# A change to a kernel

A Trainium2 kernel in Tile for eight cores. Each change is traced through the code before it is run; then its result is given, and at the end why.

## The reference

~~~python
import math
import jax, jax.numpy as jnp
from jax import lax
import numpy as np
D_MODEL = 1024
BATCH = 1
SEQ = 1024
DEPTH = 1
GRID_W = 64
N_HEADS_A = 8
HEAD_DIM = 64
W_ATTN = N_HEADS_A * HEAD_DIM
WIN_H = 8
WIN_W = 16
N_BLOCKS_B = 8
BLOCK_W = 64
W_LRU = N_BLOCKS_B * BLOCK_W
CONV_W = 4
C_LRU = 8.0
SPLITS = (W_ATTN, W_ATTN, W_ATTN, W_ATTN, W_LRU, W_LRU, D_MODEL, D_MODEL)
D_IN = sum(SPLITS)
ALPHA = (2 * DEPTH) ** 0.25
BETA = (8 * DEPTH) ** -0.25
LN_EPS = 1e-5
kernel_name = "hybrid_natten_rglru_deepnorm_encoder"
def layer_norm(x, g, b):
    xf = x.astype(jnp.float32)
    mu = jnp.mean(xf, axis=-1, keepdims=True)
    var = jnp.mean(jnp.square(xf - mu), axis=-1, keepdims=True)
    y = (xf - mu) * lax.rsqrt(var + LN_EPS)
    return (y * g.astype(jnp.float32) + b.astype(jnp.float32)).astype(x.dtype)
def neighbourhood_attention(q, k, v, rpb):
    B, S, H, Dh = q.shape
    rows = S // GRID_W
    kh = min(WIN_H, rows)
    r = jnp.arange(rows)
    c = jnp.arange(GRID_W)
    rs = jnp.clip(r - kh // 2, 0, rows - kh)
    cs = jnp.clip(c - WIN_W // 2, 0, GRID_W - WIN_W)
    key_r = rs[:, None] + jnp.arange(kh)[None, :]
    key_c = cs[:, None] + jnp.arange(WIN_W)[None, :]
    dr = key_r - r[:, None] + (WIN_H - 1)
    dc = key_c - c[:, None] + (WIN_W - 1)
    n_keys = kh * WIN_W
    scale = Dh ** -0.5
    q_rows = (q * scale).reshape(B, rows, GRID_W, H, Dh).transpose(1, 0, 2, 3, 4)
    def row_fn(args):
        q_row, kr, drr = args
        idx = (kr[None, :, None] * GRID_W + key_c[:, None, :]).reshape(GRID_W, n_keys)
        k_g = k[:, idx]
        v_g = v[:, idx]
        bias = rpb[:, drr[:, None, None], dc[None, :, :]]
        bias = bias.transpose(0, 2, 1, 3).reshape(H, GRID_W, n_keys).astype(jnp.float32)
        s = jnp.einsum('bqhd,bqnhd->bhqn', q_row, k_g).astype(jnp.float32) + bias[None]
        p = jax.nn.softmax(s, axis=-1).astype(v.dtype)
        return jnp.einsum('bhqn,bqnhd->bqhd', p, v_g)
    o = lax.map(row_fn, (q_rows, key_r, dr))
    return o.transpose(1, 0, 2, 3, 4).reshape(B, S, H * Dh)
def centred_depthwise_conv(u, w, b):
    S = u.shape[1]
    left = CONV_W // 2
    up = jnp.pad(u, ((0, 0), (left, CONV_W - 1 - left), (0, 0)))
    out = sum(up[:, j:j + S] * w[j] for j in range(CONV_W))
    return out + b
def _lin_combine(e1, e2):
    a1, b1 = e1
    a2, b2 = e2
    return a1 * a2, a2 * b1 + b2
def rg_lru(x, w_gate, b_gate, lam, reverse):
    B, S, W = x.shape
    xb = x.reshape(B, S, N_BLOCKS_B, BLOCK_W)
    g = jnp.einsum('bsnd,gnde->gbsne', xb, w_gate) + b_gate[:, None, None]
    g = jax.nn.sigmoid(g.astype(jnp.float32)).reshape(2, B, S, W)
    r_gate, i_gate = g[0], g[1]
    log_a = -C_LRU * jax.nn.softplus(-lam.astype(jnp.float32)) * r_gate
    a = jnp.exp(log_a)
    mult = jnp.sqrt(-jnp.expm1(2.0 * log_a))
    first = S - 1 if reverse else 0
    pos = jnp.arange(S)[None, :, None]
    mult = jnp.where(pos == first, 1.0, mult)
    bx = mult * i_gate * x.astype(jnp.float32)
    _, h = lax.associative_scan(_lin_combine, (a, bx), axis=1, reverse=reverse)
    return h.astype(x.dtype)
def hybrid_layer(x, w_in, rpb, conv_w, conv_b, gate_w, gate_b, lam, w_ba, w_bb, b_merge, w_out, ln_g, ln_b):
    B, S, D = x.shape
    proj = x @ w_in
    offs = list(np.cumsum(SPLITS)[:-1])
    q, k, v, z_a, u, z_b, g_a, g_b = jnp.split(proj, offs, axis=-1)
    hs = (B, S, N_HEADS_A, HEAD_DIM)
    attn = neighbourhood_attention(q.reshape(hs), k.reshape(hs), v.reshape(hs), rpb)
    y_a = attn * jax.nn.silu(z_a)
    u = centred_depthwise_conv(u, conv_w, conv_b)
    h = rg_lru(u, gate_w[0], gate_b[0], lam[0], False) + rg_lru(u, gate_w[1], gate_b[1], lam[1], True)
    y_b = h * jax.nn.silu(z_b)
    m = jax.nn.sigmoid(g_a + b_merge[0]) * (y_a @ w_ba) + jax.nn.sigmoid(g_b + b_merge[1]) * (y_b @ w_bb)
    out = m @ w_out
    return layer_norm(ALPHA * x + out, ln_g, ln_b)
def setup_float32(seed: int = 0) -> dict:
    key = jax.random.key(0)
    ks = jax.random.split(key, 16)
    f32 = jnp.float32
    D = D_MODEL
    x = jax.random.normal(ks[0], (BATCH, SEQ, D), f32)
    emb_ln_g = 1.0 + 0.01 * jax.random.normal(ks[1], (D,), f32)
    emb_ln_b = 0.01 * jax.random.normal(ks[2], (D,), f32)
    w_in = jax.random.normal(ks[3], (DEPTH, D, D_IN), f32) * D ** -0.5
    rpb = 0.1 * jax.random.normal(ks[4], (DEPTH, N_HEADS_A, 2 * WIN_H - 1, 2 * WIN_W - 1), f32)
    conv_w = jax.random.normal(ks[5], (DEPTH, CONV_W, W_LRU), f32) * CONV_W ** -0.5
    conv_b = 0.01 * jax.random.normal(ks[6], (DEPTH, W_LRU), f32)
    lru_gate_w = jax.random.normal(ks[7], (DEPTH, 2, 2, N_BLOCKS_B, BLOCK_W, BLOCK_W), f32) * BLOCK_W ** -0.5
    lru_gate_b = 0.01 * jax.random.normal(ks[8], (DEPTH, 2, 2, N_BLOCKS_B, BLOCK_W), f32)
    a_c = jax.random.uniform(ks[9], (DEPTH, 2, W_LRU), f32, 0.9, 0.999)
    a_base = a_c ** (1.0 / C_LRU)
    lru_lambda = jnp.log(a_base) - jnp.log1p(-a_base)
    w_branch_attn = jax.random.normal(ks[10], (DEPTH, W_ATTN, D), f32) * (W_ATTN ** -0.5) * BETA
    w_branch_lru = jax.random.normal(ks[11], (DEPTH, W_LRU, D), f32) * (W_LRU ** -0.5) * BETA
    b_merge = 0.01 * jax.random.normal(ks[12], (DEPTH, 2, D), f32)
    w_out = jax.random.normal(ks[13], (DEPTH, D, D), f32) * (D ** -0.5) * BETA
    ln_g = 1.0 + 0.01 * jax.random.normal(ks[14], (DEPTH, D), f32)
    ln_b = 0.01 * jax.random.normal(ks[15], (DEPTH, D), f32)
    return {"x": x, "emb_ln_g": emb_ln_g, "emb_ln_b": emb_ln_b, "w_in": w_in, "rpb": rpb,
            "conv_w": conv_w, "conv_b": conv_b, "lru_gate_w": lru_gate_w, "lru_gate_b": lru_gate_b,
            "lru_lambda": lru_lambda, "w_branch_attn": w_branch_attn, "w_branch_lru": w_branch_lru,
            "b_merge": b_merge, "w_out": w_out, "ln_g": ln_g, "ln_b": ln_b}
def reference_float32(x, emb_ln_g, emb_ln_b, w_in, rpb, conv_w, conv_b, lru_gate_w, lru_gate_b, lru_lambda,
              w_branch_attn, w_branch_lru, b_merge, w_out, ln_g, ln_b):
    h = layer_norm(x, emb_ln_g, emb_ln_b)
    for l in range(DEPTH):
        h = hybrid_layer(h, w_in[l], rpb[l], conv_w[l], conv_b[l], lru_gate_w[l], lru_gate_b[l],
                         lru_lambda[l], w_branch_attn[l], w_branch_lru[l], b_merge[l], w_out[l],
                         ln_g[l], ln_b[l])
    return h
_drawn_inputs = setup_float32
def setup_float32(seed=0):
    import zlib
    import numpy as np
    out = dict(_drawn_inputs(seed))
    spreads = {}
    factors = {'emb_ln_g': 5.257,
     'emb_ln_b': 4.091,
     'rpb': 8.0,
     'conv_b': 5.943,
     'lru_gate_b': 64.0,
     'w_branch_attn': 3.997,
     'b_merge': 35.963,
     'ln_g': 33.115,
     'ln_b': 32.956}
    for name, (base, spread) in spreads.items():
        noise = np.random.default_rng([zlib.crc32(name.encode()), seed]).standard_normal(out[name].shape)
        drawn = base * np.exp(spread * noise) if base else spread * noise
        out[name] = __import__('jax').numpy.asarray(drawn.astype(out[name].dtype))
    for name, factor in factors.items():
        out[name] = (out[name] * factor).astype(out[name].dtype)
    return out
def setup_inputs():
    return {k: jnp.asarray(v).astype(jnp.bfloat16) for k, v in setup_float32(0).items()}
def reference(**inputs):
    out = reference_float32(**{k: v.astype(jnp.float32) for k, v in inputs.items()})
    return jax.tree.map(lambda v: v.astype(jnp.bfloat16), out)
~~~

## The kernel

This version passes the check below.

~~~python
import contextlib
import math
import ml_dtypes
import numpy as np
import concourse.bass as bass
import concourse.tile as tile
from concourse import mybir
from concourse.replica_groups import get_cc_xor_peer_info
F32 = mybir.dt.float32
BF = mybir.dt.bfloat16
ACT = mybir.ActivationFunctionType
OP = mybir.AluOpType
AX = mybir.AxisListType
ALPHA = 2.0 ** 0.25
EPS = 1e-5
BIG = -(2.0 ** 20)
S8 = ("core_a", "core_b", "hbm")
GROUPS = [list(range(8))]
def input_shard_spec():
    return {
        "x": (None, S8, None),
        "rpb": (None, S8, None, None),
        "conv_w": (None, None, S8),
        "conv_b": (None, S8),
        "lru_gate_w": (None, None, None, S8, None, None),
        "lru_gate_b": (None, None, None, S8, None),
        "lru_lambda": (None, None, S8),
    }
def _mask_tables():
    rows, cols = 16, 64
    rs = np.clip(np.arange(rows) - 4, 0, 8)
    cs = np.clip(np.arange(cols) - 8, 0, 48)
    q = np.zeros((64, rows, cols), np.float32)
    k = np.zeros((64, rows, cols), np.float32)
    for a in range(9):
        q[a] = (rs == a)[:, None]
        kr = np.arange(rows)
        k[a] = np.where((kr >= a) & (kr < a + 8), 0.0, BIG)[:, None]
    for a in range(49):
        q[9 + a] = (cs == a)[None, :]
        kc = np.arange(cols)
        k[9 + a] = np.where((kc >= a) & (kc < a + 16), 0.0, BIG)[None, :]
    q = q.reshape(64, 2, 8, 4, 16)[:, :, ::-1, :, ::-1].transpose(0, 1, 3, 2, 4)
    return np.ascontiguousarray(q.reshape(64, 1024)).astype(ml_dtypes.bfloat16), k.reshape(64, 1024).astype(ml_dtypes.bfloat16)
def _route(arm, r, xor):
    p = get_cc_xor_peer_info(arm.logical, xor)
    return r ^ xor, p.peer_pid, p.peer_routing_id, p.peer_dma_mask
def _split_masks(routes, counts=None):
    counts = counts or [2] * len(routes)
    far = [i for i, t in enumerate(routes) if t[3] != 0xFFFF]
    near = [i for i, t in enumerate(routes) if t[3] == 0xFFFF]
    used = 0
    masks = [0] * len(routes)
    for i in far + near:
        n = 0
        for e in range(16):
            if n < counts[i] and (routes[i][3] >> e) & 1 and not (used >> e) & 1:
                masks[i] |= 1 << e
                used |= 1 << e
                n += 1
        assert n == counts[i]
    return masks
def _ap(t, offset, dims):
    return bass.AP(t, offset, dims)
def kernel(tc, ins, outs):
    nc = tc.nc
    out = outs[0]
    x = ins["x"]
    w_in = ins["w_in"]
    ET = mybir.EngineType
    def hd(a):
        return a.tensor if isinstance(a, bass.AP) else a
    qm_np, km_np = _mask_tables()
    bf = ml_dtypes.bfloat16
    ident_d = nc.inline_tensor(np.eye(128).astype(bf), name="ident_c")
    qm_d = nc.inline_tensor(qm_np, name="qmask_c")
    km_d = nc.inline_tensor(km_np, name="kmask_c")
    pid = {}
    with contextlib.ExitStack() as es:
        cp = es.enter_context(tc.sbuf_pool(name="const", bufs=1))
        wk = es.enter_context(tc.sbuf_pool(name="work", bufs=2))
        wk4 = es.enter_context(tc.sbuf_pool(name="work4", bufs=4))
        pm = es.enter_context(tc.psum_pool(name="pmm", bufs=4))
        pt = es.enter_context(tc.psum_pool(name="ptr", bufs=3))
        pv = es.enter_context(tc.psum_pool(name="ppv", bufs=1))
        dp = es.enter_context(tc.tile_pool(name="dram", bufs=1, space=bass.MemoryType.DRAM))
        es.enter_context(tc.manual_schedule(engines={ET.PE, ET.Activation, ET.SP, ET.DVE, ET.Pool}))
        def T(name, shape, dt=BF):
            return cp.tile(shape, dt, name=name)
        wr = T("wr", [128, 3, 8, 128])
        BASES = [2560, 2048, 512, 1024, 0, 1536]
        ident2 = T("ident2", [128, 128])
        ident = ident2[:, :]
        vecs = T("vecs", [32, 128])
        def wslice(j):
            nc.sync.dma_start(wr[:, j // 2, :, 64 * (j % 2):64 * (j % 2) + 64], w_in[0].rearrange("(k p) c -> p k c", p=128)[:, :, bass.ds(pid["sp"] * 64 + BASES[j], 64)])
        xo = T("xo", [128, 1024])
        PAD = 160
        rpad = dp.tile([1, PAD * 2 + 465], BF, name="rpad")
        rph = ins["rpb"][0, 0].rearrange("a b -> (a b)").unsqueeze(0)
        rt = rpad[:, :]
        hT = [T(f"hT{kk}", [128, 8, 2, 128]) for kk in range(4)]
        hx = es.enter_context(contextlib.ExitStack())
        cc = hx.enter_context(tc.collective(replica_groups=GROUPS, shared_outs=[h[:] for h in hT], sems=8))
        for c, q in ((0, nc.sync), (1, nc.scalar)):
            q.dma_start(xo[:, c * 512:(c + 1) * 512], x[0, :, c * 512:(c + 1) * 512])
        nc.scalar.dma_start(ident2[:], ident_d[:, :])
        nc.sync.dma_start(vecs[0:8, :], ins["emb_ln_g"][:].rearrange("(k p) -> k p", p=128))
        nc.gpsimd.dma_start(vecs[8:16, :], ins["emb_ln_b"][:].rearrange("(k p) -> k p", p=128))
        nc.gpsimd.dma_start(vecs[16:32, :], ins["b_merge"][0].rearrange("t (k p) -> (t k) p", p=128))
        pid["sp"] = nc.sync.partition_id()
        for j in range(4):
            wslice(j)
        gb = T("gb", [128, 2])
        cw = T("cw", [128, 4])
        lam = T("lam", [128, 1])
        cb = T("cb", [128, 1])
        nc.sync.dma_start(rpad[:, PAD:PAD + 465], rph)
        nc.sync.dma_start(_ap(rt.tensor, rt.offset + 0, [[PAD + 465, 2], [1, PAD]]), _ap(rph.tensor, rph.offset, [[0, 2], [1, PAD]]))
        for d in range(2):
            nc.sync.dma_start(cw[64 * d:64 * d + 64], _ap(hd(ins["conv_w"]), 0, [[1, 64], [64, 4]]), allow_slow_non_contiguous=True)
        nc.sync.dma_start(lam[:], ins["lru_lambda"][0].rearrange("a c -> (a c)").unsqueeze(1))
        nc.sync.dma_start(cb[:], _ap(hd(ins["conv_b"]), 0, [[0, 2], [1, 64], [1, 1]]), allow_slow_non_contiguous=True)
        for d in range(2):
            nc.sync.dma_start(gb[64 * d:64 * d + 64], _ap(hd(ins["lru_gate_b"]), 128 * d, [[1, 64], [64, 2]]), allow_slow_non_contiguous=True)
        warm = T("warm", [128, 512])
        nc.vector.memset(warm[:], 0.0)
        epsc = T("epsc", [128, 4], F32)
        for c, val in enumerate((EPS, EPS / (ALPHA * ALPHA), 1e-30, math.log(0.125 / ALPHA))):
            nc.vector.memset(epsc[:, c:c + 1], val)
        u2 = T("u2", [128, 1027])
        nc.gpsimd.memset(u2[:, 0:2], 0.0)
        nc.gpsimd.memset(u2[:, 1024:1027], 0.0)
        gw = T("gw", [128, 2, 128])
        nc.gpsimd.memset(gw[:], 0.0)
        nc.scalar.preload_act_table_set("natural_log_exp_and_others")
        qT = T("qT", [128, 1024])
        kT = T("kT", [128, 1024])
        def warmup(n):
            ps = pm.tile([128, 512], F32, name="mm")
            for _ in range(n):
                nc.tensor.matmul(ps[:], warm[:, 0:128], warm[:], start=True, stop=True)
        warmup(10)
        vT = T("vT", [128, 32], F32)
        hb = T("hb", [128, 16], F32)
        def vec_prep():
            vps = pm.tile([128, 32], BF, name="mm")
            nc.tensor.transpose(vps[:], vecs[:], ident[0:32, 0:32])
            nc.vector.tensor_copy(vT[:], vps[:])
            nc.vector.tensor_scalar(hb[:], vps[:, 16:32], 0.5, None, OP.mult)
        mvs = T("mvs", [128, 2], F32)
        rstd = T("rstd", [128, 1], F32)
        st1 = T("st1", [128, 2, 6], F32)
        ho = T("ho", [128, 8, 128])
        dn = T("dn", [128, 4, 128])
        ones = T("ones", [128, 128])
        nc.vector.memset(ones[:], 1.0)
        HS = [slice(0, 512), slice(512, 1024)]
        def own_stats():
            for c in range(2):
                nc.vector.bn_stats(st1[:, c, :], xo[:, HS[c]])
            nc.vector.bn_aggr(mvs[:], st1[:].rearrange("p a b -> p (a b)"))
            nc.scalar.activation(rstd[:], mvs[:, 1:2], ACT.Ln, bias=epsc[:, 0:1])
            nc.scalar.activation(rstd[:], rstd[:], ACT.Exp, scale=-0.5)
            nmr1 = T("nmr1", [128, 1], F32)
            nc.vector.scalar_tensor_tensor(nmr1[:], mvs[:, 0:1], -1.0, rstd[:], OP.mult, OP.mult)
            nc.vector.tensor_scalar(dn[:, 0, :], ident, rstd[:], None, OP.mult)
            nc.scalar.activation(dn[:, 2, :], ident, ACT.Copy, scale=nmr1[:])
            nc.vector.scalar_tensor_tensor(dn[:, 1, :], ident, rstd[:], dn[:, 0, :], OP.mult, OP.subtract)
            nc.vector.scalar_tensor_tensor(dn[:, 3, :], ident, nmr1[:], dn[:, 2, :], OP.mult, OP.subtract)
        def own_tr():
            tps = [pl.tile([128, 128], F32, name=nm) for pl, nm in ((pt, "tr"), (pt, "tr"), (pt, "tr"), (pv, "pv"), (pm, "mm"), (pm, "mm"), (pm, "mm"), (pm, "mm"))]
            for kk, ts in ((0, (0, 1)), (1, (0, 1)), (0, (2, 3)), (1, (2, 3)), (2, range(4)), (3, range(4))):
                for t in ts:
                    for k in (2 * kk, 2 * kk + 1):
                        nc.tensor.matmul(tps[k][:], xo[:, k * 128:(k + 1) * 128] if t < 2 else ones[:], dn[:, t, :], start=(t == 0), stop=(t == 3))
            return tps
        def own_ev(tps, kk):
            for k in (2 * kk, 2 * kk + 1):
                src = tps[k][:]
                if k % 2:
                    nc.scalar.activation(ho[:, k, :], src, ACT.Identity, scale=vT[:, k:k + 1], bias=vT[:, 8 + k:9 + k])
                else:
                    nc.vector.tensor_scalar(ho[:, k, :], src, vT[:, k:k + 1], vT[:, 8 + k:9 + k], OP.mult, OP.add)
        def h_send(cc):
            for arm in tc.SwitchCoreId([ET.Pool], n=128):
                r = arm.logical % 8
                own = [_route(arm, r, xr) for xr in (1, 2, 4, 6)]
                own_masks = _split_masks(own, [4, 4, 4, 4])
                pair = [own[0]] * 3
                pair_masks = _split_masks(pair, [5, 5, 5])
                def first(kk):
                    cc.remote_dma_fused([
                        bass.RemoteDMATransfer(dma_engine_mask=m, src=ho[:, 2 * kk:2 * kk + 2, :],
                                               dst=bass.Dst(hT[kk][:, r, :, :], rid=rid, pnc=pnc, write_sem=cc.sems[kk if i >= 1 else 4 + kk].sem))
                        for i, ((_, pnc, rid, _), m) in enumerate(zip(own, own_masks))])
                def second(kk):
                    cc.wait_inc(cc.sems[kk], 12, acquire=[hT[kk][:, r ^ xr, :, :] for xr in (2, 4, 6)])
                    cc.remote_dma_fused([
                        bass.RemoteDMATransfer(dma_engine_mask=m, src=hT[kk][:, r ^ xr, :, :],
                                               dst=bass.Dst(hT[kk][:, r ^ xr, :, :], rid=p[2], pnc=p[1], write_sem=cc.sems[4 + kk].sem))
                        for xr, p, m in zip((2, 4, 6), pair, pair_masks)])
                first(0)
                first(1)
                second(0)
                first(2)
                second(1)
                first(3)
                second(2)
                second(3)
        def proj(hf, c, ps=None, ks=range(8)):
            if ps is None:
                ps = pm.tile([128, 512], F32, name="mm")
            for k in ks:
                nc.tensor.matmul(ps[:].rearrange("p (r c) -> p r c", c=128), wr[:, c, k, :], hT[k // 2][:, 4 * hf:4 * hf + 4, k % 2, :], start=(k == 0), stop=(k == 7))
            return ps
        K0 = [0, 8, 24, 40]
        W = [24, 32, 32, 24]
        szb = T("szb", [64, 1024])
        sza = T("sza", [128, 1024])
        vN = T("vN", [128, 1024])
        vTt = T("vTt", [128, 4, 512])
        def ev_u2(ps, hf):
            nc.vector.tensor_copy(u2[0:64, 2 + hf * 512:2 + hf * 512 + 512], ps[64:128, :])
            nc.scalar.activation(u2[64:128, 1 + hf * 512:1 + hf * 512 + 512], ps[64:128, :], ACT.Copy)
        def silu_b1(ps, hf):
            nc.scalar.activation(szb[:, HS[hf]], ps[0:64, :], ACT.Tanh, scale=0.5)
        def silu_b2(ps, hf):
            sl = HS[hf]
            nc.vector.scalar_tensor_tensor(szb[:, sl], szb[:, sl], 1.0, ps[0:64, :], OP.add, OP.mult)
        def ev_k(ps, hf):
            nc.vector.tensor_scalar(kT[0:64, HS[hf]], ps[0:64, :], 0.125, None, OP.mult)
        def ev_v(ps, hf):
            nc.vector.tensor_scalar(vN[64:128, HS[hf]], ps[64:128, :], 0.25 / ALPHA, None, OP.mult)
            vn3 = vN[:, :].rearrange("p (r c) -> p r c", c=64)
            for g in range(4):
                nc.gpsimd.tensor_copy(vTt[64:128, g, 8 * W[g] * hf:8 * W[g] * (hf + 1)].rearrange("p (r c) -> p r c", c=W[g]), vn3[64:128, 8 * hf:8 * hf + 8, K0[g]:K0[g] + W[g]])
        def ev_q(ps, hf):
            src = ps[0:64, :].rearrange("p (r g c) -> p r g c", g=4, c=16)[:, ::-1, :, ::-1]
            dst = qT[0:64, HS[hf]].rearrange("p (g r c) -> p r g c", g=4, c=16)
            nc.vector.tensor_copy(dst, src)
        def silu_a1(ps, hf):
            nc.scalar.activation(sza[64:128, HS[hf]], ps[64:128, :], ACT.Tanh, scale=0.5)
        def silu_a2(ps, hf):
            sl = HS[hf]
            nc.vector.scalar_tensor_tensor(sza[64:128, sl], sza[64:128, sl], 1.0, ps[64:128, :], OP.add, OP.mult)
        lsm = T("lsm", [128, 6], F32)
        gbh = T("gbh", [128, 2], F32)
        cbf = T("cbf", [128, 1], F32)
        dg = T("dg", [128, 2, 2, 64])
        def lru_consts_act():
            nc.scalar.activation(lsm[:, 0:1], lam[:], ACT.Abs)
            nc.scalar.activation(lsm[:, 1:2], lsm[:, 0:1], ACT.Exp, scale=-1.0)
            nc.scalar.activation(lsm[:, 2:3], lsm[:, 1:2], ACT.Ln, bias=1.0)
        def lru_consts():
            nc.vector.tensor_scalar(lsm[:, 3:4], lam[:], -1.0, 0.0, OP.mult, OP.max)
            nc.vector.tensor_tensor(lsm[:, 3:4], lsm[:, 3:4], lsm[:, 2:3], OP.add)
            nc.vector.tensor_scalar(lsm[:, 4:5], lsm[:, 3:4], -4.0, None, OP.mult)
            nc.vector.tensor_scalar(lsm[:, 5:6], lsm[:, 3:4], 4.0, None, OP.mult)
            nc.vector.tensor_scalar(gbh[:], gb[:], 0.5, None, OP.mult)
            nc.vector.tensor_copy(cbf[:], cb[:])
        def lru_dg():
            for d in range(2):
                bc = [64, 2, 2, 64]
                nc.gpsimd.tensor_tensor(dg[64 * d:64 * d + 64], ident[64 * d:64 * d + 64, 64 * d:64 * d + 64].unsqueeze(1).unsqueeze(1).broadcast_to(bc),
                                        cw[64 * d:64 * d + 64, d:4:2].unsqueeze(2).unsqueeze(3).broadcast_to(bc), OP.mult)
        uc = T("uc", [128, 1024])
        tr_ = T("th_r", [128, 1024])
        ti = T("th_i", [128, 1024], F32)
        la = T("la", [128, 1024], F32)
        lq = T("lq", [128, 1024], F32)
        lm = T("lm", [128, 1024], F32)
        hh = T("hh", [128, 1024])
        hl = T("hl", [128, 1], F32)
        def lru_conv():
            pss = []
            for hf in range(2):
                ps = pt.tile([128, 512], F32, name="tr")
                for j in range(2):
                    nc.tensor.matmul(ps[:], dg[:, j, :, :].rearrange("p a b -> p (a b)"), u2[:, hf * 512 + 2 * j:hf * 512 + 2 * j + 512], start=(j == 0), stop=(j == 1))
                pss.append(ps)
            nc.scalar.activation(uc[0:64, HS[0]], pss[0][0:64, :], ACT.Identity, bias=cbf[0:64, :])
            nc.scalar.activation(uc[64:128, HS[0]], pss[1][64:128, ::-1], ACT.Identity, bias=cbf[64:128, :])
            nc.vector.tensor_scalar(uc[64:128, HS[1]], pss[0][64:128, ::-1], cbf[64:128, :], None, OP.add)
            nc.vector.tensor_scalar(uc[0:64, HS[1]], pss[1][0:64, :], cbf[0:64, :], None, OP.add)
        def lru_gate(c, g, dst):
            ps = pt.tile([128, 512], F32, name="tr")
            nc.tensor.matmul(ps[:], gw[:, g, :], uc[:, HS[c]], start=True, stop=True)
            nc.scalar.activation(dst[:, HS[c]], ps[:], ACT.Tanh, scale=0.5, bias=gbh[:, g:g + 1])
        def lru_la(c):
            sl = HS[c]
            nc.scalar.activation(la[:, sl], tr_[:, sl], ACT.Exp, scale=lsm[:, 4:5], bias=lsm[:, 4:5])
            nc.gpsimd.tensor_tensor(lm[:, sl], la[:, sl], la[:, sl], OP.mult)
        def lru_lq(c):
            sl = HS[c]
            nc.scalar.activation(lq[:, sl], tr_[:, sl], ACT.Tanh, scale=lsm[:, 5:6], bias=lsm[:, 5:6])
            nc.gpsimd.tensor_tensor(lm[:, sl], lm[:, sl], lq[:, sl], OP.mult)
            nc.gpsimd.tensor_tensor(lm[:, sl], lm[:, sl], lq[:, sl], OP.add)
        def lru_i(c):
            sl = HS[c]
            nc.vector.scalar_tensor_tensor(ti[:, sl], ti[:, sl], 1.0, uc[:, sl], OP.add, OP.mult)
        def lru_ln(c):
            sl = HS[c]
            nc.scalar.activation(lm[:, sl], lm[:, sl], ACT.Ln, bias=epsc[:, 2:3])
        def lru_sq(c):
            sl = HS[c]
            nc.scalar.activation(lm[:, sl], lm[:, sl], ACT.Exp, scale=0.5, bias=epsc[:, 3:4])
        def lru_x(c):
            sl = HS[c]
            if c == 0:
                nc.gpsimd.memset(lm[:, 0:1], 0.125 / ALPHA)
            nc.gpsimd.tensor_tensor(ti[:, sl], ti[:, sl], lm[:, sl], OP.mult)
        def lru_scan(c):
            sl = HS[c]
            init = 0.0 if c == 0 else hl[:, 0:1]
            nc.vector.tensor_tensor_scan(hh[:, sl], la[:, sl], ti[:, sl], init, OP.mult, OP.add)
            if c == 0:
                nc.vector.tensor_copy(hl[:], hh[:, 511:512])
        yt = T("yt", [128, 1024])
        hs = T("hs", [64, 1024])
        def lru_shift(hf):
            nc.scalar.activation(hs[:, HS[hf]], hh[64:128, HS[1 - hf]][:, ::-1], ACT.Copy)
        def lru_y(hf):
            sl = HS[hf]
            nc.vector.tensor_tensor(hs[:, sl], hh[0:64, sl], hs[:, sl], OP.add)
            nc.vector.tensor_tensor(yt[0:64, sl], hs[:, sl], szb[:, sl], OP.mult)
        KIND = [0, 1, 1, 2]
        bias = T("bias", [128, 6, 384])
        gate_d = dp.tile([1, 8], BF, name="gate_d")
        ub = dp.tile([3, 16, 23 * 32], BF, name="ub")
        def late_small_loads():
            q = nc.gpsimd
            for d in range(2):
                q.dma_start(gw[64 * d:64 * d + 64, :, 64 * d:64 * d + 64],
                            ins["lru_gate_w"][0, d, :, 0].rearrange("g d e -> d g e"))
        wg = T("wg", [128, 8, 2048])
        wb = T("wb", [128, 4, 1024])
        wa = T("wa", [128, 4, 1024])
        wo = T("wo", [128, 4, 1024])
        wo2 = [wg[:, 0:4, 1536:2048], wg[:, 4:8, 1536:2048]]
        lngb = T("lngb", [128, 2, 1024])
        def bulk_loads():
            q = nc.sync
            ut = ub[:, :, :]
            for s in range(3):
                q.dma_start(ub[s].rearrange("p (r j) -> p r j", j=32),
                            _ap(rt.tensor, rt.offset + PAD - 4 * 31 - 8 * s, [[1, 16], [31, 23], [1, 32]]))
            def wgl(c):
                q.dma_start(wg[:, :, c * 512:(c + 1) * 512],
                            w_in[0].rearrange("(k p) c -> p k c", p=128)[:, :, 3072 + c * 512:3072 + (c + 1) * 512])
            def biasl(R, s):
                q.dma_start(bias[:, R * 3 + s, :],
                            _ap(ut.tensor, ut.offset + s * 16 * 736 + (4 - 4 * R) * 32, [[32, 8], [736, 16], [1, 384]]))
            for t in range(3):
                biasl(0, t)
            yield
            q.dma_start(gate_d[:, :], hT[3][0:1, 0, 0, 0:8])
            wslice(4)
            wslice(5)
            wgl(0)
            q.dma_start(qT[64:128, :], qm_d[:, :])
            q.dma_start(kT[64:128, :], km_d[:, :])
            for t in range(3):
                biasl(1, t)
            for c in range(1, 4):
                wgl(c)
            q.dma_start(lngb[:, 0, :], _ap(hd(ins["ln_g"]), 0, [[0, 128], [1, 1024]]))
            q.dma_start(lngb[:, 1, :], _ap(hd(ins["ln_b"]), 0, [[0, 128], [1, 1024]]))
            q.dma_start(wa[:], ins["w_branch_attn"][0].rearrange("(j p) n -> p j n", p=128))
            q.dma_start(wb[:], ins["w_branch_lru"][0].rearrange("(j p) n -> p j n", p=128))
            yield
        def wol(h):
            nc.sync.dma_start(wo[:, :, HS[h]], ins["w_out"][0, 0:512, HS[h]].rearrange("(k p) n -> p k n", p=128))
        def mid_loads():
            nc.sync.dma_start(gate_d[:, :], yt[64:65, 1016:1024])
            wol(0)
        def late_loads(h):
            if h == 0:
                nc.sync.dma_start(gate_d[:, :], yt[0:1, 504:512])
                wol(1)
            nc.sync.dma_start(wo2[h], ins["w_out"][0, 512:1024, h * 512:(h + 1) * 512].rearrange("(k p) n -> p k n", p=128))
        va = T("va", [128, 4, 4, 128])
        k3 = kT[:, :].rearrange("p (r c) -> p r c", c=64)
        z3 = sza[:, :].rearrange("p (r c) -> p r c", c=64)
        y3 = yt[:, :].rearrange("p (r c) -> p r c", c=64)
        vps_ = []
        def v_tr():
            vps2 = pt.tile([128, 4, 4, 64], BF, name="tr")
            for rc in range(4):
                for g in range(4):
                    nc.tensor.transpose(vps2[:, rc, g, :], vTt[64:128, g, 4 * W[g] * rc:4 * W[g] * rc + 128], ident[64:128, 64:128])
            vps_.append(vps2)
        def v_ev():
            nc.vector.tensor_copy(va[:, :, :, 64:128], vps_[0][:])
        def att_s(R, g):
            ps = pm.tile([128, 12 * W[g]], F32, name="mm")
            qs = slice(R * 512 + g * 128, R * 512 + g * 128 + 128)
            nc.tensor.matmul(ps[:], qT[:, qs], k3[:, 4 * R:4 * R + 12, K0[g]:K0[g] + W[g]], start=True, stop=True)
            return ps, R, g
        def att_m(sc):
            ps, R, g = sc
            w = W[g]
            c0 = 8 if g == 3 else 0
            b3 = bias[:, R * 3 + KIND[g], :].rearrange("p (r c) -> p r c", c=32)[:, :, c0:c0 + w]
            mx = wk4.tile([128, 1], F32, name="mx")
            ng = wk4.tile([128, 12 * w], F32, name=f"ng{w}")
            v3 = "p (r c) -> p r c"
            nc.vector.tensor_tensor_reduce(ng[:].rearrange(v3, c=w), ps[:].rearrange(v3, c=w), b3, -1.0, 3.0e38, OP.add, OP.min, mx[:])
            return ng, mx
        def att_e(mxs):
            ng, mx = mxs
            n = ng.shape[1]
            p = wk4.tile([128, n], BF, name=f"p{n}")
            sm = wk4.tile([128, 1], F32, name="sm")
            nc.scalar.activation(p[:], ng[:], ACT.Exp, bias=mx[:], scale=-1.0, accum_out=sm[:])
            return p, sm
        def att_me(ps):
            return att_e(att_m(ps))
        def att_n(pair):
            p, sm = pair
            rv = wk4.tile([128, 1], F32, name="rv")
            nc.vector.reciprocal(rv[:], sm[:])
            nc.vector.tensor_scalar(p[:], p[:], rv[:], None, OP.mult)
            return p
        def att_t(R, g, p, act=False):
            kw = 4 * W[g]
            tp = pt.tile([128, 3, 128], BF, name="tr")
            for c in range(3):
                nc.tensor.transpose(tp[0:kw, c, :], p[:, c * kw:(c + 1) * kw], ident)
            pT = wk4.tile([128, 3, 128], BF, name="pT")
            if act:
                nc.scalar.activation(pT[0:kw], tp[0:kw], ACT.Copy)
            else:
                nc.vector.tensor_copy(pT[0:kw], tp[0:kw])
            return pT
        def att_v(R, g, pT, po):
            kw = 4 * W[g]
            for c in range(3):
                nc.tensor.matmul(po[:, g, :], va[0:kw, R + c, g, :], pT[0:kw, c, :], start=(c == 0), stop=(c == 2))
        def att_out(R, po):
            nc.vector.tensor_tensor(y3[64:128, 8 * R:8 * R + 8, :].rearrange("p r (g c) -> p g r c", c=16),
                                    po[64:128, :, ::-1].rearrange("p g (r c) -> p g r c", c=16),
                                    z3[64:128, 8 * R:8 * R + 8, :].rearrange("p r (g c) -> p g r c", c=16), OP.mult)
        sg = T("sg", [128, 16, 128])
        gps = {}
        def gate_mm(mc):
            if mc % 4 == 0:
                gps[mc // 4] = pt.tile([128, 4, 128], F32, name="tr") if mc // 4 == 1 else pm.tile([128, 4, 128], F32, name="mm")
            ps = gps[mc // 4]
            for k in range(8):
                nc.tensor.matmul(ps[:, mc % 4, :], wg[:, k, mc * 128:(mc + 1) * 128], ho[:, k, :], start=(k == 0), stop=(k == 7))
        def gate_act(b4):
            for m in range(4):
                mc = b4 * 4 + m
                nc.scalar.activation(sg[:, mc, :], gps[b4][:, m, :], ACT.Tanh, scale=0.5, bias=hb[:, mc:mc + 1])
        def sends(cc, moves):
            for arm in tc.SwitchCoreId([ET.Pool], n=128):
                r = arm.logical % 8
                routes = [_route(arm, r, xr) for xr in range(8)]
                masks = _split_masks(routes)
                for p0, dst_t, sem in moves:
                    cc.remote_dma_fused([
                        bass.RemoteDMATransfer(dma_engine_mask=m, src=yt[p0:p0 + 64, d * 128:(d + 1) * 128],
                                               dst=bass.Dst(dst_t[64 * (r % 2):64 * (r % 2) + 64, r // 2, :], rid=rid, pnc=pnc, write_sem=sem.sem))
                        for (d, pnc, rid, _), m in zip(routes, masks)])
        bps = {}
        def branch_b(hb2):
            pb = pt.tile([128, 4, 128], F32, name="tr")
            for m in range(4):
                mc = hb2 * 4 + m
                for j in range(4):
                    nc.tensor.matmul(pb[:, m, :], wb[:, j, mc * 128:(mc + 1) * 128], ybr[:, j, :], start=(j == 0), stop=(j == 3))
            bps[hb2] = pb
        mT = T("mT", [128, 8, 128])
        aps = {}
        def branch_a(hb2):
            pa = pt.tile([128, 4, 128], F32, name="tr")
            for m in range(4):
                mc = hb2 * 4 + m
                for j in range(4):
                    nc.tensor.matmul(pa[:, m, :], wa[:, j, mc * 128:(mc + 1) * 128], yar[:, j, :], start=(j == 0), stop=(j == 3))
            t1 = cp.tile([128, 4, 128], F32, name=f"t1_{hb2}")
            nc.vector.scalar_tensor_tensor(t1[:], sg[:, hb2 * 4:hb2 * 4 + 4, :], 1.0, pa[:], OP.add, OP.mult)
            aps[hb2] = t1
        def branch_m(hb2, n):
            for a in range(0, 4, n):
                t2 = wk4.tile([128, n, 128], F32, name=f"t2_{n}")
                nc.vector.scalar_tensor_tensor(t2[:], sg[:, 8 + hb2 * 4 + a:8 + hb2 * 4 + a + n, :], 1.0, bps[hb2][:, a:a + n, :], OP.add, OP.mult)
                nc.vector.tensor_tensor(mT[:, hb2 * 4 + a:hb2 * 4 + a + n, :], t2[:], aps[hb2][:, a:a + n, :], OP.add)
        loads = bulk_loads()
        next(loads)
        own_stats()
        late_small_loads()
        nc.gpsimd.memset(va[:, :, :, 0:64], 0.0)
        nc.gpsimd.memset(vTt[64:128, 0:4:3, 384:416], 0.0)
        vec_prep()
        tps = own_tr()
        for kk in range(4):
            own_ev(tps, kk)
        for arm in tc.SwitchCoreId([ET.DVE], n=128):
            for kk in range(4):
                nc.vector.tensor_copy(hT[kk][:, arm.logical % 8, :, :], ho[:, 2 * kk:2 * kk + 2, :])
        h_send(cc)
        for kk in range(4):
            cc.wait_inc(cc.sems[4 + kk], 19, acquire=[hT[kk][:]])
        next(loads)
        hx.close()
        lru_dg()
        ybr = T("ybr", [128, 4, 128])
        yar = T("yar", [128, 4, 128])
        hx = es.enter_context(contextlib.ExitStack())
        cc = hx.enter_context(tc.collective(replica_groups=GROUPS, shared_outs=[ybr[:], yar[:]], sems=2))
        sb_, sa_ = cc.sems
        warmup(11)
        lru_consts_act()
        nc.scalar.preload_act_table_set("exp_and_others")
        lru_consts()
        pz0 = pz1 = pk0 = None
        for kk in range(4):
            ks = (2 * kk, 2 * kk + 1)
            pz0 = proj(0, 0, pz0, ks)
            pz1 = proj(1, 0, pz1, ks)
            pk0 = proj(0, 1, pk0, ks)
        ev_u2(pz0, 0)
        ev_u2(pz1, 1)
        pk1 = proj(1, 1, None, range(4))
        silu_b1(pz0, 0)
        silu_b1(pz1, 1)
        ev_k(pk0, 0)
        ev_v(pk0, 0)
        silu_b2(pz0, 0)
        lru_conv()
        proj(1, 1, pk1, range(4, 8))
        ev_v(pk1, 1)
        silu_b2(pz1, 1)
        lru_gate(0, 0, tr_)
        lru_gate(0, 1, ti)
        pq0 = proj(0, 2, None, range(4))
        ev_k(pk1, 1)
        lru_gate(1, 0, tr_)
        lru_gate(1, 1, ti)
        proj(0, 2, pq0, range(4, 8))
        lru_i(0)
        lru_la(0)
        lru_lq(0)
        ev_q(pq0, 0)
        lru_i(1)
        silu_a1(pq0, 0)
        tiles = [(R, g) for R in range(2) for g in range(4)]
        ps_, pts, pns, pe_ = {}, {}, {}, {}
        pq1 = proj(1, 2, None, range(2))
        v_tr()
        v_ev()
        ps_[0] = att_s(*tiles[0])
        pe_[0] = att_me(ps_[0])
        silu_a2(pq0, 0)
        lru_la(1)
        ps_[1] = att_s(*tiles[1])
        proj(1, 2, pq1, range(2, 6))
        ps_[2] = att_s(*tiles[2])
        proj(1, 2, pq1, range(6, 8))
        pns[0] = att_n(pe_[0])
        pe_[1] = att_me(ps_[1])
        pe_[2] = att_me(ps_[2])
        pns[1] = att_n(pe_[1])
        ev_q(pq1, 1)
        lru_lq(1)
        silu_a1(pq1, 1)
        pos_ = [pv.tile([128, 4, 128], F32, name="pv"), None]
        for i in range(8):
            if i > 1 and i + 1 < 8:
                pns[i + 1] = att_n(pe_[i + 1])
            pts[i] = att_t(*tiles[i], pns[i], act=(i > 5))
            if i + 3 < 8:
                ps_[i + 3] = att_s(*tiles[i + 3])
                pe_[i + 3] = att_me(ps_[i + 3])
            if i == 5:
                pos_[1] = pm.tile([128, 4, 128], F32, name="mm")
            if i == 0:
                pns[2] = att_n(pe_[2])
                silu_a2(pq1, 1)
                nc.scalar.preload_act_table_set("natural_log_exp_and_others")
            elif i == 1:
                lru_ln(0)
            elif i == 2:
                lru_sq(0)
                lru_x(0)
            elif i == 3:
                lru_ln(1)
            elif i == 4:
                lru_sq(1)
                lru_x(1)
            elif i == 6:
                lru_scan(0)
            elif i == 7:
                lru_scan(1)
            gate_mm(i)
            if i > 0:
                att_v(*tiles[i - 1], pts[i - 1], pos_[tiles[i - 1][0]])
            if i == 6:
                att_out(0, pos_[0])
        att_v(*tiles[7], pts[7], pos_[1])
        nc.scalar.preload_act_table_set("exp_and_others")
        lru_shift(1)
        att_out(1, pos_[1])
        mid_loads()
        lru_shift(0)
        gate_act(0)
        gate_act(1)
        for mc in range(8, 16):
            gate_mm(mc)
        gate_act(2)
        lru_y(1)
        lru_y(0)
        sends(cc, ((64, yar, sa_), (0, ybr, sb_)))
        late_loads(0)
        late_loads(1)
        gate_act(3)
        cc.wait_inc(sa_, 16, acquire=[yar[:]])
        cc.wait_inc(sb_, 16, acquire=[ybr[:]])
        branch_a(0)
        branch_a(1)
        branch_b(0)
        branch_m(0, 2)
        branch_b(1)
        parts = [(0, 512), (512, 768), (768, 896), (896, 1024)]
        pos = [pm.tile([128, c1 - c0], F32, name="mm") for c0, c1 in parts]
        for pi, (c0, c1) in enumerate(parts):
            for kc in range(c0 // 128, c1 // 128):
                nc.tensor.matmul(pos[pi][:, kc * 128 - c0:kc * 128 - c0 + 128], ho[:, kc, :], ident, start=(kc * 128 == c0), stop=False, skip_group_check=True)
        branch_m(1, 4)
        hx.close()
        nc.scalar.preload_act_table_set("natural_log_exp_and_others")
        fin = T("fin", [128, 1024])
        st2 = T("st2", [128, 4, 6], F32)
        for kh in range(2):
            for pi, (c0, c1) in enumerate(parts):
                for k in range(4 * kh, 4 * kh + 4):
                    nc.tensor.matmul(pos[pi][:], mT[:, k, :], wo[:, k, c0:c1] if kh == 0 else wo2[c0 // 512][:, k - 4, c0 % 512:c0 % 512 + c1 - c0], start=False, stop=(k == 7), skip_group_check=True)
        for pi in range(4):
            nc.vector.bn_stats(st2[:, pi, :], pos[pi][:])
        mv2 = T("mv2", [128, 2], F32)
        nc.vector.bn_aggr(mv2[:], st2[:].rearrange("p a b -> p (a b)"))
        rs2 = T("rs2", [128, 1], F32)
        nmr = T("nmr", [128, 1], F32)
        tn = T("tn", [128, 512], F32)
        t1b = T("t1b", [128, 512])
        nc.scalar.activation(rs2[:], mv2[:, 1:2], ACT.Ln, bias=epsc[:, 1:2])
        nc.scalar.activation(rs2[:], rs2[:], ACT.Exp, scale=-0.5)
        for n in range(2):
            sl = slice(256 * n, 256 * n + 256)
            nc.vector.scalar_tensor_tensor(tn[:, sl], pos[0][:, sl], mv2[:, 0:1], lngb[:, 0, sl], OP.subtract, OP.mult)
            nc.vector.scalar_tensor_tensor(fin[:, sl], tn[:, sl], rs2[:], lngb[:, 1, sl], OP.mult, OP.add)
            if n == 0:
                nc.vector.scalar_tensor_tensor(nmr[:], mv2[:, 0:1], -1.0, rs2[:], OP.mult, OP.mult)
        for c0, c1, src in ((0, 256, pos[1][:]), (256, 384, pos[2][:]), (384, 512, pos[3][:])):
            nc.scalar.activation(t1b[:, c0:c1], src, ACT.Identity, scale=rs2[:], bias=nmr[:])
        for n in range(2):
            sl = slice(256 * n, 256 * n + 256)
            hi = slice(512 + 256 * n, 768 + 256 * n)
            nc.vector.tensor_tensor(t1b[:, sl], t1b[:, sl], lngb[:, 0, hi], OP.mult)
            nc.vector.tensor_tensor(fin[:, hi], t1b[:, sl], lngb[:, 1, hi], OP.add)
        ga = T("ga", [128, 8, 1024])
        FS = [slice(256 * n, 256 * n + 256) for n in range(4)]
        with tc.collective(replica_groups=GROUPS, shared_outs=[ga[:]], sems=8) as cc:
            for arm in tc.SwitchCoreId([mybir.EngineType.Pool], n=128):
                r = arm.logical % 8
                if r == 0:
                    cc.wait_entry_barrier(synchronizes=[ga[:]])
                    for n in range(4):
                        cc.wait_inc(cc.sems[2 * n], 3 * 16, acquire=[ga[:, 1:4, FS[n]]])
                        cc.wait_inc(cc.sems[2 * n + 1], 4 * 8, acquire=[ga[:, 4:8, FS[n]]])
                else:
                    _, pnc, rid, mask = _route(arm, r, r)
                    for n in range(4):
                        cc.remote_dma(ga[:, r, FS[n]], fin[:, FS[n]], remote_sem=cc.sems[2 * n + (r >= 4)], pid=pnc, routing_id=rid, dma_engine_mask=mask)
        o3 = out[0].rearrange("(r p) f -> p r f", p=128)
        for arm in tc.SwitchCoreId([ET.SP, ET.Activation], n=128):
            if arm.logical % 8 == 0:
                for sl in (FS[0], FS[1], HS[1]):
                    nc.scalar.dma_start(o3[:, 0, sl], fin[:, sl])
                for n in range(4):
                    nc.sync.dma_start(o3[:, 1:4, FS[n]], ga[:, 1:4, FS[n]])
                    nc.sync.dma_start(o3[:, 4:8, FS[n]], ga[:, 4:8, FS[n]])
~~~

## The check

Each version is built for the chip and then run in the instruction-level simulator with its race detector on. The run must end, and the outputs must be finite and agree with the reference within bounds. A version can fail by a data race, a semaphore race, a deadlock, NaN or inf, wrong values, a read of memory that it has not written, or a refusal by the build. The simulator fills memory that was never written with NaN and refuses most reads of bytes that still belong to an earlier tile. Tile gives a tile its slot at its first write; tiles of one tag take their slots in the order in which the code first writes them, while other ready work may be reordered; a deadlock over slots is found when the kernel is built.

## Change 1, to the kernel above

~~~diff
--- before.py
+++ after.py
@@ -126,7 +126,7 @@
         warm = T("warm", [128, 512])
         nc.vector.memset(warm[:], 0.0)
         epsc = T("epsc", [128, 4], F32)
-        for c, val in enumerate((EPS, EPS / (ALPHA * ALPHA), 1e-30, math.log(0.125 / ALPHA))):
+        for c, val in enumerate((EPS, EPS / (ALPHA * ALPHA), 1e-30, 0.0)):
             nc.vector.memset(epsc[:, c:c + 1], val)
         u2 = T("u2", [128, 1027])
         nc.gpsimd.memset(u2[:, 0:2], 0.0)
@@ -299,12 +299,9 @@
         def lru_i(c):
             sl = HS[c]
             nc.vector.scalar_tensor_tensor(ti[:, sl], ti[:, sl], 1.0, uc[:, sl], OP.add, OP.mult)
-        def lru_ln(c):
-            sl = HS[c]
-            nc.scalar.activation(lm[:, sl], lm[:, sl], ACT.Ln, bias=epsc[:, 2:3])
         def lru_sq(c):
             sl = HS[c]
-            nc.scalar.activation(lm[:, sl], lm[:, sl], ACT.Exp, scale=0.5, bias=epsc[:, 3:4])
+            nc.scalar.activation(lm[:, sl], lm[:, sl], ACT.Sqrt, scale=(0.125 / ALPHA) ** 2)
         def lru_x(c):
             sl = HS[c]
             if c == 0:
@@ -416,12 +413,16 @@
             return p, sm
         def att_me(ps):
             return att_e(att_m(ps))
-        def att_n(pair):
-            p, sm = pair
+        def att_r(pair):
             rv = wk4.tile([128, 1], F32, name="rv")
-            nc.vector.reciprocal(rv[:], sm[:])
+            nc.vector.reciprocal(rv[:], pair[1][:])
+            return pair[0], rv
+        def att_p(pr):
+            p, rv = pr
             nc.vector.tensor_scalar(p[:], p[:], rv[:], None, OP.mult)
             return p
+        def att_n(pair):
+            return att_p(att_r(pair))
         def att_t(R, g, p, act=False):
             kw = 4 * W[g]
             tp = pt.tile([128, 3, 128], BF, name="tr")
@@ -567,47 +568,45 @@
         lru_lq(1)
         silu_a1(pq1, 1)
         pos_ = [pv.tile([128, 4, 128], F32, name="pv"), None]
+        gates = [[0, 1], [2], [3], [4], [5], [6], [7], [8]]
         for i in range(8):
-            if i > 1 and i + 1 < 8:
-                pns[i + 1] = att_n(pe_[i + 1])
-            pts[i] = att_t(*tiles[i], pns[i], act=(i > 5))
             if i + 3 < 8:
                 ps_[i + 3] = att_s(*tiles[i + 3])
+            pts[i] = att_t(*tiles[i], pns[i], act=(0 < i < 5))
+            nr = att_r(pe_[i + 1]) if 2 < i + 1 < 8 else None
+            if i + 3 < 8:
                 pe_[i + 3] = att_me(ps_[i + 3])
-            if i == 5:
-                pos_[1] = pm.tile([128, 4, 128], F32, name="mm")
+            if nr:
+                pns[i + 1] = att_p(nr)
             if i == 0:
                 pns[2] = att_n(pe_[2])
                 silu_a2(pq1, 1)
-                nc.scalar.preload_act_table_set("natural_log_exp_and_others")
-            elif i == 1:
-                lru_ln(0)
-            elif i == 2:
+            elif i == 4:
+                nc.scalar.preload_act_table_set("sqrt_and_others")
                 lru_sq(0)
+                lru_sq(1)
                 lru_x(0)
-            elif i == 3:
-                lru_ln(1)
-            elif i == 4:
-                lru_sq(1)
                 lru_x(1)
-            elif i == 6:
+                nc.scalar.preload_act_table_set("exp_and_others")
+            elif i == 5:
+                pos_[1] = pm.tile([128, 4, 128], F32, name="mm")
+            elif i == 7:
                 lru_scan(0)
-            elif i == 7:
-                lru_scan(1)
-            gate_mm(i)
+                lru_shift(1)
+            for mc in gates[i]:
+                gate_mm(mc)
             if i > 0:
                 att_v(*tiles[i - 1], pts[i - 1], pos_[tiles[i - 1][0]])
-            if i == 6:
+            if i == 5:
                 att_out(0, pos_[0])
         att_v(*tiles[7], pts[7], pos_[1])
-        nc.scalar.preload_act_table_set("exp_and_others")
-        lru_shift(1)
         att_out(1, pos_[1])
         mid_loads()
+        lru_scan(1)
         lru_shift(0)
         gate_act(0)
         gate_act(1)
-        for mc in range(8, 16):
+        for mc in range(9, 16):
             gate_mm(mc)
         gate_act(2)
         lru_y(1)
~~~

### Trace

1. Hunks in order.
 - `epsc` column 3 becomes 0.0.
 - `lru_ln` is removed. `lru_sq` becomes one ScalarE `Sqrt` on `lm[:, sl]`, with an immediate scale and no bias operand.
 - `att_n` is split into `att_r` (tag `rv`) and `att_p`.
 - In the loop, `att_s` moves before `att_t`, and `act=` now holds for i = 1..4. The reciprocal, `att_me` and the scaling interleave. The LRU calls move, and so do table sets. `gates` spreads `gate_mm(0..8)` over tags `mm` and `tr`. `att_out(0)` moves from i=6 to i=5.
 - After the loop, `lru_scan(1)` follows `mid_loads()`, `lru_shift(1)` has gone into i=7, and `gate_mm` starts at 9.

2. `epsc`. Does any reader still want columns 2 or 3? Column 2 fed `lru_ln` and column 3 fed the old `lru_sq`; both readers are gone. Columns 0 and 1 keep their values for `own_stats` and the final `rs2`. The new 0.0 is never read.

3. Values of `Sqrt`. The old pair gave exp(0.5·ln(lm+1e-30) + ln(0.125/ALPHA)) = (0.125/ALPHA)·sqrt(lm). The new form gives sqrt(lm·(0.125/ALPHA)²), the same number. Can `lm` be negative, now that no 1e-30 guards it? `lsm[:, 5:6]` is 4·softplus, at least 0. `tr_` is a tanh, at least -1, so the argument of `lq` is c·t + c with the same c. It is exactly 0 at t = -1 and never below. So `lq` is at least 0, and `lm = la*la*lq + lq` is at least 0. Sqrt(0) is 0 and finite. Measured Sqrt error in the Trainium skill (ScalarE activation LUTs) is 58 ULP, far under bf16 rounding.

4. Table sets. Before the loop the last preload is `"exp_and_others"`, and nothing in the loop uses Ln any more. ACT by trip:
 - i=0: Exp for tile 3. i=1: Copy, Exp for tile 4.
 - i=4: Copy for tile 4, Exp for tile 7, load sqrt, `lru_sq(0)`, `lru_sq(1)`, load exp.
 - i=7: `lru_shift(1)`, a Copy. Afterwards come `lru_shift(0)` and the Tanh of `gate_act`.

 The skill lists exp, tanh and filler copies in the exp set, and Sqrt is the anchor of the sqrt set. The final Ln still has its own `preload_act_table_set("natural_log_exp_and_others")`. Nothing runs under the wrong set.

5. LRU order. `lm` halves are finished on Pool by `lru_lq(0)` and `lru_lq(1)`, both before the loop. At i=4 `lru_sq` rewrites both halves, then `lru_x(0)` sets `lm[:, 0:1]` to 0.125/ALPHA and multiplies into `ti`. The memset follows `lru_sq(0)` in code, so the overwrite survives. `lru_scan(0)` at i=7 reads `ti[:, 0:512]` and writes `hh[:, 0:512]` and `hl`. Does `lru_shift(1)` read a half not yet scanned? Its source is `HS[1 - 1]` = 0:512, just written. `lru_scan(1)` comes after the loop, reads `hl` and fills 512:1024, then `lru_shift(0)` reads that half. `lru_y(1)` and `lru_y(0)` come later still. Tile tracks these edges between engines.

6. Attention indices. `pns[0]` and `pns[1]` exist before the loop. i=0: `nr` is None since 2 < 1 is false; `att_n(pe_[2])` makes `pns[2]`. i=1: 2 < 2 is false, so tile 2 is not scaled twice. i=2: `att_r(pe_[3])`, and `pe_[3]` came at i=0. i=6: `att_r(pe_[7])`, made at i=4. i=7: none. Every `pns[i]` precedes `att_t(i)`.

7. `work4` slots. `p288`/`ng24` serve tiles 0, 3, 4, 7, and `p384`/`ng32` tiles 1, 2, 5, 6: four each, no wrap. `sm` wraps: `sm[7]` at i=4 needs `att_r` of tile 3, done at i=2; `sm[6]` at i=3 needs tile 2, done at i=0. `pT[4]` needs `att_v` of tile 0, issued at i=1. `rv[4]` at i=3 needs the `att_p` of tile 0, before the loop.

8. Tag `mm`, 4 slots. Before the loop pq1, ps0, ps1 and ps2 occupy them. Can `att_s(3)`, now ahead of `att_t(0)`, block PE for ever? ps0, ps1 and ps2 were drained by `att_m` before the loop, with no dependence on later PE work. ps3 and gps[0] take freed slots. pq1 is released at i=0 by `silu_a2(pq1, 1)`, whose ACT and DVE predecessors stand earlier. gps[0] then holds one slot until `gate_act(0)`; ps4 to ps7 rotate in the other three. At i=5 pos_[1] takes one (first write is `att_v` of tile 4, that same trip). At i=7 `gate_mm(8)` opens gps[2]. Held: gps[0], pos_[1], gps[2]: three of four. gps[3], opened at mc=12, takes the fourth, last held by a drained score tile.

9. Tag `tr`, 3 slots. gps[1] now opens at i=3 through `gates[3] = [4]` and holds to `gate_act(1)`. Transposes rotate over two slots: tp(5) needs tp(3) drained by ACT at i=3, and tp(7) needs tp(5) drained by DVE at i=5. Those drains wait only on earlier PE transposes.

10. In-order cycle at the densest trip, i=4. PE: `att_s(7)`, `att_t(4)`, `gate_mm(5)`, `att_v(3)`. ACT: pT copy 4, Exp 7, the two Sqrt. DVE: reciprocal 5, `att_m(7)`, scale 5. Reciprocal 5 needs Exp 5 of i=2; `att_m(7)` needs `att_s(7)`, the first PE item; Exp 7 needs `att_m(7)`. Everything points backwards. At i=7, ACT's shift waits on DVE's scan(0), which waits on Pool's `lru_x(0)` of i=4, which waits on ACT's Sqrt of i=4; that chain ends too.

11. `att_out(0)` at i=5. Are all four groups of pos_[0] written? `att_v` of tile 3 runs at i=4, so they are. pos_[0] and pos_[1] are in different banks, and the sza half was gated by `silu_a2(pq0, 0)`.

12. Gate groups. `gates` covers 0..8 and the tail 9..15, sixteen in all. `gate_mm(8)` and `gate_mm(9)` share gps[2] but the first group is closed by k=7 before the next start clears bank bits, so its data stays. Chunk 8 reads `wg` columns 1024:1152, loaded before `wa`; the overwritten columns 1536:2048 belong to chunks 12..15, which precede `late_loads`.

13. Forecast: no fault emerges. The riskiest new access is the unguarded `Sqrt` of `lm`; it closes because `lq` has scale and bias both `lsm[:, 5:6]`, keeping it non-negative. The slot order with gps[2] opened early closes on a free fourth slot. The version should pass.

Verdict before the run: it passes the check (chance of passing: 90 in 100).

### Result

The version passed the check.

## Why change 1 passed

A near version gave wrong values:

~~~text
AssertionError: relative error 3.813884e-02 > 2e-2
assert 0.038138835579445786 < 0.02
~~~

From that version to this one:

~~~diff
--- before.py
+++ after.py
@@ -571,8 +571,9 @@
         gates = [[0, 1], [2], [3], [4], [5], [6], [7], [8]]
         for i in range(8):
-            pts[i] = att_t(*tiles[i], pns[i], act=(0 < i < 5))
-            nr = att_r(pe_[i + 1]) if 1 < i + 1 < 8 else None
             if i + 3 < 8:
                 ps_[i + 3] = att_s(*tiles[i + 3])
+            pts[i] = att_t(*tiles[i], pns[i], act=(0 < i < 5))
+            nr = att_r(pe_[i + 1]) if 2 < i + 1 < 8 else None
+            if i + 3 < 8:
                 pe_[i + 3] = att_me(ps_[i + 3])
             if nr:
~~~

The riskiest spot is the split of `att_n` into `att_r` and `att_p`, because `att_p` scales `p` in place and so must run exactly once per tile. Tiles 0 and 1 are scaled before the loop and tile 2 by `pns[2] = att_n(pe_[2])` at i=0. The line `nr = att_r(pe_[i + 1]) if 2 < i + 1 < 8 else None` then covers i+1 = 3 to 7 only, each once and before its `att_t`.

The near version had `1 < i + 1 < 8`. At i=1 that admits tile 2 again: `att_r(pe_[2])` recomputes 1/sum from the unchanged `sm`, and `att_p` multiplies the normalised `p` by it a second time, ahead of `att_t` at i=2. Tile 2's attention is then too small by its softmax sum. Everything stays ordered and finite, which fits the message `relative error 3.813884e-02 > 2e-2`. The other edit, `att_s` moved before `att_t`, changes no operand and likely plays no part; neither edit was run alone. The deciding rule, one normalisation per tile, comes from the code.

The `Sqrt` stays finite because scale and bias of `lq` are both `lsm[:, 5:6]`.

The trace in hindsight. The forecast was right. Step 6 decided it: "2 < 2 is false, so tile 2 is not scaled twice" is precisely the condition that the near version lacked.

Step 3 overreaches with "Measured Sqrt error ... is 58 ULP, far under bf16 rounding". The skill's 58 covers inputs in [1,2); here the scale (0.125/ALPHA)² is about 0.011 and `lm` is at most 2, so inputs stay below about 0.023. The generation budget is 65536 ULP, about 2^-7, which is not under bf16 rounding. The simulator's pass settles the values there; accuracy on a chip is not run.

The slot counts recount correctly: three of four `mm` slots held at i=7, and `gps[1]` taking one `tr` slot at i=3. Step 9's "Those drains wait only on earlier PE transposes" is too narrow. The copy of tp(3) also stands behind Exp 5 in ACT's queue, and the copy of tp(5) also needs the `pT` slot that `att_v` of tile 1 frees. These waits too lead back to earlier PE work, so the conclusion holds. The pass settles those doubts.

To carry over. When a software-pipelined loop gets a split or moved in-place update, list per index every call before and inside the loop, and check at the guard's boundary value that each tile is updated exactly once before its reader.
